# A change to a kernel

A Trainium2 kernel in raw Bass. Each change is traced through the code before it is run; then its result is given, and at the end why.

## The inputs

From the reference program:

~~~python
D_MODEL = 1024
BATCH = 1
SEQ = 512
DEPTH = 2
HG_HEADS = 4
HG_DIM = 128
HG_WIDTH = HG_HEADS * HG_DIM
HG_CHUNK = 64
NSA_HEADS = 8
NSA_KV_HEADS = 2
NSA_GROUP = NSA_HEADS // NSA_KV_HEADS
NSA_DIM = 64
NSA_WIDTH = NSA_HEADS * NSA_DIM
NSA_KV_WIDTH = NSA_KV_HEADS * NSA_DIM
CMP_LEN = 32
CMP_STRIDE = 16
CMP_HIDDEN = 256
SLC_LEN = 64
SLC_TOP = 16
SLC_QBLOCK = 32
WINDOW = 512
SWA_QBLOCK = 128
N_BRANCH = 3
MIX_WIDTH = HG_WIDTH + NSA_WIDTH
D_FF = ((8 * D_MODEL + 3 * 256 - 1) // (3 * 256)) * 256
ROPE_THETA = 10000.0
RMS_EPS = 1e-6
NEG = -1e30
FORCED_SCORE = 1e9
IN_SPLITS = (HG_WIDTH, HG_WIDTH, HG_WIDTH, HG_WIDTH, NSA_WIDTH,
             NSA_KV_WIDTH, NSA_KV_WIDTH, NSA_KV_WIDTH, NSA_KV_WIDTH, NSA_KV_WIDTH, NSA_KV_WIDTH,
             NSA_HEADS * N_BRANCH)
IN_WIDTH = sum(IN_SPLITS)
IN_SPLIT_POINTS = tuple(int(v) for v in np.cumsum(IN_SPLITS)[:-1])
DEPTH_2 = 1
HEAD_DIM = 64
FOX_HEADS = 8
FOX_WIDTH = FOX_HEADS * HEAD_DIM
DIFF_HEADS = 4
def setup_inputs(seed=0):
    out = dict(first_inputs(seed))
    for name, value in second_inputs(seed + 1).items():
        if name != "x":
            out[name + "_2"] = value
    return out
def setup_inputs(seed=0):
    import zlib
    import numpy as np
    out = dict(_drawn_inputs(seed))
    spreads = {}
    factors = {'hg_lb_logits': 5.621,
     'q_gain': 4.261,
     'k_gain': 4.115,
     'cmp_pe_k': 3.168,
     'g_mix_2': 3.455,
     'b_fgate_2': 4.58,
     'lambda_q2_2': 3.255,
     'lambda_k2_2': 8.0,
     'g_diff_sub_2': 7.875,
     'g_cross_2': 8.0,
     'g_mem_2': 8.0,
     'g_ffn_2': 2.915,
     'b_group_2': 8.0,
     'b_expert_2': 8.0,
     'g_final_2': 2.757}
    for name, (base, spread) in spreads.items():
        noise = np.random.default_rng([zlib.crc32(name.encode()), seed]).standard_normal(out[name].shape)
        drawn = base * np.exp(spread * noise) if base else spread * noise
        out[name] = __import__('jax').numpy.asarray(drawn.astype(out[name].dtype))
    for name, factor in factors.items():
        out[name] = (out[name] * factor).astype(out[name].dtype)
    return out
~~~

## The kernel

This version passes the check below. Parts that the changes do not touch are left out, as marked.

~~~python
from contextlib import ExitStack
import numpy as np
import concourse.bass as bass
from concourse import mybir
F32 = mybir.dt.float32
F32R = mybir.dt.float32r
BF16 = mybir.dt.bfloat16
I32 = mybir.dt.int32
ALU = mybir.AluOpType
ACT = mybir.ActivationFunctionType
AX = mybir.AxisListType
P = 128
T = 512
D = 1024
# ... lines 15 to 18 left out
CMP_N = (T - 32) // 16 + 1
FF = 2816
FFC = FF // P
RING = 4
MEM = 256
# ... lines 24 to 32 left out
T_CMP = 26
# ... lines 34 to 68 left out
    sc=72, mx=72, p=72, rc=32, ps=64, tr=72, pt=72, pv=36,
# ... lines 70 to 74 left out
def build(nc, ring_w, xT_in, cols_in, misc_in, tabs_in, masks_in, par_in, sel_in, pos_in, memT_in, gfin_in,
          w_gate, w_up, w_down, hm_dram, y_dram, out):
    ctx = ExitStack()
    with ctx:
        def sb(name, shape, dt=F32):
            return ctx.enter_context(nc.sbuf_tensor(name, shape, dt))
        PS = ctx.enter_context(nc.psum_tensor("PS", [P, 8, 512], F32))
# ... lines 82 to 90 left out
        ring = sb("ring", [P, RING, 1024])
# ... lines 92 to 105 left out
        lnb = sb("lnb", [P, T])
# ... lines 107 to 126 left out
        mixT = at_(3584, 8, T)
# ... lines 128 to 142 left out
        woh = [arena_r[:, 9728 + T * k:9728 + T * k + T] for k in range(4)]
        wol = [xl[:, 2 + k, :] for k in range(4)]
# ... lines 145 to 155 left out
        weight = dict(G=(arena[:, 8192:12288], arena[:, 0:4096]), U=(arena[:, 12288:16384], arena[:, 4096:8192]),
                      D=(arena[:, 16384:20480], xraw[:, KO * T:]))
# ... lines 158 to 166 left out
        ftmp = sb("ftmp", [P, 2, T])
# ... lines 168 to 172 left out
        one = sb("one", [P, 1])
        gtmp = sb("gtmp", [P, 8 * P])
        xs, = aliased(F32R, ("xs", [P, 2, 2, T]))
        qgn = sb("qgn", [P, 4, T])
        first_down = (whi_f[:, :, :].rearrange("p a b -> p (a b)"), qgn[:, :, :].rearrange("p a b -> p (a b)"))
        qg, qnb = qgn[:, 0:2, :], qgn[:, 2:4, :]
        rrs = sb("rrs", [P, 2, T])
        rstd = rrs[:, 0, :]
# ... lines 181 to 187 stand in the diff
        kcr = sb("kcr", [P, 32])
        nmx = sb("nmx", [P, 4, 4])
        Lt = sb("Lt", [P, 2, 24])
# ... lines 191 to 193 left out
        mixtok = ftmp[:, 0, :]
# ... lines 195 to 197 left out
        sems = {k: ctx.enter_context(nc.semaphore(k)) for k in EV}
        slot = [ctx.enter_context(nc.semaphore(f"slot{i}")) for i in range(RING)]
# ... lines 200 to 264 left out
        def nth(name, l, n):
            return l * EV[name] + (n + CREDIT.get(name, 0))
# ... lines 267 to 300 left out
        def causal_item(kind, qt, q, kk, pv, L, extra=()):
# ... lines 302 to 369 left out
        NSA = nsa_items()
# ... lines 371 to 376 left out
        def evicted(s):
            return s // NSA_QT if s >= 0 and s % NSA_QT == NSA_QT - 1 and s < len(NSA) else None
# ... lines 379 to 385 stand in the diff
            return part[0] if part and part[1] == 3 else None
        def gate_parts(it):
# ... lines 388 to 398 left out
        def _(sp):
# ... lines 400 to 404 left out
            def load_tiles(first, end):
                with sp.Fori(first // RING, end // RING) as i:
                    for s in range(RING):
                        sp.wait_ge(sems["tile"], i * RING + (s + 1))
                        sp.dma_start(ring[:, s, :], ring_w[i * RING + s]).then_inc(slot[s], 16)
# ... lines 410 to 419 left out
            def load(w, i, u, e, h, free=False):
# ... lines 421 to 423 left out
                src = {"G": w_gate, "U": w_up, "D": w_down}[w][e]
                sp.dma_start(weight[w][u % 2][:, half], src[:, half]).then_inc(MS["w" + w][2 * (u % 2) + h], 16)
# ... lines 426 to 471 left out
        def _(pool):
            def split(base, t, second=None):
# ... lines 474 to 482 left out
                                        ).then_inc(sems["split"], 1)
            def unsplit(base, t):
                pool.wait_ge(slot[t % RING], base * (16 // RING) + 16 * (t // RING + 1))
                pool.wait_ge(sems["split"], base + t)
                pool.sem_inc(sems["whi"], 1)
                pool.sem_inc(sems["split"], 1)
            def decayed(l, h, half):
# ... lines 490 to 492 left out
                for j in range(LEVELS)[4 * half:4 * half + 4]:
                    w = 64 >> j
                    e = E[:, j, :].rearrange("p (n two w) -> p n two w", two=2, w=w)
                    kv = kT[:, h, :].rearrange("p (n two w) -> p n two w", two=2, w=w)
# ... lines 497 to 576 left out
        def _(act_e):
# ... lines 578 to 582 left out
            def norm_rstd(l, n, hn, m, mem=False):
                ln_exp_tables()
                w = MEM if mem else T
                for c in range(KO):
                    if hn is not None:
                        act_e.wait_ge(sems["h"], nth("h", l, 8 * hn + c + 1 - 8))
                    if mem:
                        if c >= 2:
                            act_e.wait_ge(sems["sqsum"], nth("sqsum", l, c))
                        dst, src = sq2[:, c % 2, 0:w], memn[:, c, :]
                    else:
                        dst, src = sqe[:, c, :], xT[:, c, :]
# ... lines 595 to 600 left out
                if m is not None:
                    for c in range(KO):
                        act_e.wait_ge(sems["xr"], nth("xr", l, 8 * m + c + 1))
                        nc.scalar.activation(xh[:, c, :], xr[:, c, :], ACT.Identity).then_inc(sems["xh"], 1)
            def late_norm(l):
# ... lines 606 to 612 left out
                nc.scalar.activation(lnb[:, :], PS[:, 4, :], ACT.Ln, bias=eps[:, 0:1]).then_inc(a_ch, 1)
                act_e.wait_ge(a_ch, a_step())
                nc.scalar.activation(rstd[:, :], lnb[:, :], ACT.Exp, scale=-0.5).then_inc(sems["rstd"], 1)
# ... lines 616 to 619 left out
            def head_squares(l, h):
                if h >= 2:
                    act_e.wait_ge(sems["hst"], nth("hst", l, h - 1))
                nc.scalar.activation(sq2[:, h % 2, :], mixT[:, h, :], ACT.Square).then_inc(sems["hsq"], 1)
# ... lines 624 to 631 left out
            def evac(l, t):
                act_e.wait_ge(sems["tile"], nth("tile", l, tile_of(t) + 1))
                src = PS[:, t % 2, :]
# ... lines 635 to 647 left out
            def step(l, kind, i):
# ... lines 649 to 655 left out
                elif kind == "gate_h":
                    ln_exp_tables()
                    act_e.wait_ge(sems["f"], nth("f", l, i + 1))
                    nc.scalar.activation(ftmp[:, i % 2, :], ftmp[:, i % 2, :], ACT.Ln).then_inc(sems["ln"], 1)
# ... lines 660 to 670 left out
                elif kind == "hi" and i == 3:
                    act_e.wait_ge(sems["tile"], nth("tile", l, T_HI + 4))
                    for st in range(4):
                        nc.scalar.activation(Vh[:, st, :], PS[:, 2 + st, :], ACT.Identity).then_inc(sems["vh"], 1)
                elif kind == "v" and i == 1:
                    act_e.wait_ge(sems["tile"], nth("tile", l, T_V + 2))
                    act_e.wait_ge(sems["dbuild"], nth("dbuild", l, 2))
                    for half in range(2):
                        nc.scalar.activation(Vn[:, 2 * half:2 * half + 2, :],
                                             PS[:, 2 + half, :].rearrange("p (a b) -> p a b", b=256), ACT.Identity
                                             ).then_inc(sems["vn"], 1)
                elif kind == "rs":
                    n = T if i < 6 else CMP_N
                    ln_exp_tables()
                    act_e.wait_ge(sems["stat"], nth("stat", l, i + 1))
# ... lines 686 to 692 stand in the diff
                                         ).then_inc(sems["rrstd"], 1)
                elif kind == "gatem":
                    act_e.wait_ge(sems["gatem"], nth("gatem", l, 1))
                    tables["set"] = None
                    act_e.wait_ge(sems["kqexp"], nth("kqexp", l, 4))
                    nc.scalar.activation(ftmp[0:24, 0, :], PS[0:24, 0, :], ACT.Sigmoid).then_inc(sems["gate"], 1)
                elif kind == "gatet":
                    act_e.wait_ge(sems["gatet"], nth("gatet", l, 1))
                    nc.scalar.activation(gates[:, :, :], PS[:, 0, :].rearrange("p (a b) -> p a b", b=P)[:, :, 0:24],
                                         ACT.Identity).then_inc(sems["gates"], 1)
                elif kind == "qs":
                    act_e.wait_ge(sems["rope"], nth("rope", l, i + 1))
# ... lines 705 to 712 left out
                elif kind == "ks":
                    act_e.wait_ge(sems["rope"], nth("rope", l, 4 + i + 1))
# ... lines 715 to 720 left out
                elif kind == "cmph":
                    act_e.wait_ge(sems["tile"], nth("tile", l, T_CMP + 4 * i + 4))
# ... lines 723 to 725 left out
                elif kind == "cmpo":
                    act_e.wait_ge(sems["kc"], nth("kc", l, 1))
                    rope_evac(l, 6, PS[:, 1, 0:CMP_N], CMP_N).then_inc(sems["kce"], 1)
                elif kind == "ket":
                    act_e.wait_ge(sems["ket"], nth("ket", l, i + 1))
                    nc.scalar.activation(keT[:, i, :, :], PS[:, 5 - i % 2, :].rearrange("p (a b) -> p a b", b=P),
                                         ACT.Identity).then_inc(sems["kec"], 1)
                elif kind == "state":
                    act_e.wait_ge(sems["osum"], nth("osum", l, i + 1))
                    nc.scalar.activation(mixT[:, 0:4, i * P:(i + 1) * P],
                                         PS[:, 6 + i % 2, :].rearrange("p (a b) -> p a b", b=P),
                                         ACT.Identity).then_inc(sems["oc"], 1)
                elif kind == "hn":
                    ln_exp_tables()
                    if i == 0:
                        act_e.wait_ge(sems["oc"], nth("oc", l, 4))
# ... lines 742 to 745 left out
                    if i >= 1:
                        act_e.wait_ge(sems["hrs"], nth("hrs", l, i))
                    if i >= 2:
                        act_e.wait_ge(sems["hn"], nth("hn", l, i - 1))
# ... lines 750 to 759 stand in the diff
                    def body(j):
                        for u in range(2):
                            act_e.wait_ge(sems["scaled"], l * (2 * FFC) + j * 4 + (2 * u + 1))
                            act_e.wait_ge(sems["act"], l * FFC + j * 2 + (u + 1))
                            nc.scalar.activation(sq2[:, u, :], ftmp[:, u, :], ACT.Silu).then_inc(sems["silu"], 1)
# ... lines 765 to 767 left out
            def step2(kind, i):
# ... lines 769 to 778 left out
                elif kind == "feat":
                    act_e.wait_ge(sems["tile"], nth("tile", l, tile2_of(i) + 1))
                    src = PS[:, i % 2, :]
# ... lines 782 to 785 left out
                    elif i < 16:
                        r = i - 8
                        act_e.wait_ge(sems["rope"], nth("rope", l, max(r - 1, 0)))
# ... lines 789 to 794 left out
                elif kind == "flog":
# ... lines 796 to 799 left out
                    nc.scalar.activation(qg[0:8, 0, :], lnb[0:8, :], ACT.Abs).then_inc(a_ch, 1)
# ... lines 801 to 805 left out
                elif kind == "tok":
                    t0, nt, dst, sem = TOK2[i]
# ... lines 808 to 810 left out
                    for st in range(n):
                        nc.scalar.activation(buf[:, st, :], PS[:, 2 + st, 0:w], ACT.Identity).then_inc(sems[sem], 1)
                elif kind == "sel":
                    act_e.wait_ge(sems["rope"], nth("rope", l, 8))
                    act_e.dma_start(sel, sel_in).then_inc(sems["sel"], 16)
                elif kind == "selr":
                    act_e.wait_ge(sems["sel"], 16)
                    nc.scalar.activation(sel_r, sel, ACT.Identity).then_inc(sems["act_once"], 1)
# ... lines 819 to 829 left out
            def gate_evac(l, n):
                i = 18 + n // 4
                act_e.wait_ge(sems["tile"], nth("tile", l, tile2_of(i) + 1))
                nc.scalar.activation(sga[:, i - 18, :], PS[:, 2, :], ACT.Identity).then_inc(sems["evac"], 1)
            def attend_nsa(l):
                ln_exp_tables()
                for s in range(len(NSA) + NSA_V + 1):
                    it = item_at(NSA, s)
                    if it:
# ... lines 839 to 842 left out
                        if it["kind"] == "cmp":
                            ins = nc.scalar.activation(Pr8[k % 8][:, 0:P], Pr8[k % 8][:, 0:P], ACT.Exp)
                        else:
                            ins = nc.scalar.activation(Pr8[k % 8][:, 0:n], PS[:, NSA_BANKS[k % 3], 0:n], ACT.Exp,
# ... lines 847 to 852 stand in the diff
                        act_e.wait_ge(sems["rc"], nth("rc", l, it["f"] // 2 + 1))
                        nc.scalar.activation(Pr8[k % 8][:, 0:n], Pr8[k % 8][:, 0:n], ACT.Identity,
                                             scale=Rc[:, it["f"] % 8:it["f"] % 8 + 1]).then_inc(sems["ps"], 1)
                    qt = evicted(s - NSA_V)
                    if qt is not None:
                        act_e.wait_ge(sems["pv"], nth("pv", l, 9 * (qt + 1)))
                        nc.scalar.activation(oth[:, :, qt * P:qt * P + P],
                                             PS[:, 5 + (qt + 1) % 2, :].rearrange("p (j t) -> p j t", t=P),
                                             ACT.Identity).then_inc(sems["yh"], 1)
            def attend(l, items):
                ln_exp_tables()
                for s in range(len(items) + 5):
                    if items is BL2:
# ... lines 866 to 868 left out
                        for c in late_chunks(items[s] if s < len(items) else None):
# ... lines 870 to 872 left out
                            nc.scalar.activation(xh[:, c, done], y_mix[c], ACT.Identity).then_inc(sems["yh"], 1)
# ... lines 874 to 910 left out
            nc.scalar.activation(lnb[0:36, :], PS[0:36, 0, :], ACT.Identity).then_inc(MS["lgs"], 1)
# ... lines 912 to 916 left out
            for g in range(16):
# ... lines 918 to 921 left out
                dst = (hmt[qt] if g < 8 else xtok[:, qt, :])[:, half * T:half * T + T]
                nc.scalar.activation(dst, PS[:, 4 + g % 4, :], ACT.Identity).then_inc(MS["te"], 1)
# ... lines 924 to 928 left out
            def xgt_a(i, u):
                act_e.wait_ge(MS["xt"], lin(i, u, 1, 1))
                act_e.wait_ge(MS["gm"], lin(i, u, 2, -2))
                nc.scalar.activation(xgT[u % 2], turned[:, :, 0:TB], ACT.Identity).then_inc(MS["xea"], 1)
# ... lines 933 to 964 left out
        def _(v):
# ... lines 966 to 981 left out
            def step(l, kind, i):
# ... lines 983 to 1009 left out
                elif kind == "scan":
# ... lines 1011 to 1020 left out
                    kv = kdb[:, i % 2, :].rearrange("p (c t) -> p c t", t=P)
# ... lines 1022 to 1054 left out
                elif kind == "rs":
                    n = T if i < 6 else CMP_N
                    v.wait_ge(sems["rrstd"], nth("rrstd", l, i + 1))
                    if i >= 2:
                        v.wait_ge(sems["rope"], nth("rope", l, i - 1))
                    nc.vector.tensor_tensor(qnb[:, i % 2, 0:n], qg[:, i % 2, 0:n], rrs[:, i % 2, 0:n], ALU.mult
                                            ).then_inc(sems["qn"], 1)
                elif kind == "rr":
                    n = T if i < 6 else CMP_N
                    cs, sn = (cos, sin) if i < 6 else (cos[:, 31::16], sin[:, 31::16])
                    dst = qr[:, i, :] if i < 4 else kr[:, i - 4, :] if i < 6 else kcr[:, 0:CMP_N]
# ... lines 1066 to 1072 stand in the diff
                    nc.vector.tensor_tensor(dst, gtmp[:, 0:n], gtmp[:, T:T + n], ALU.add).then_inc(sems["rope"], 1)
                    v.wait_ge(sems["rope"], nth("rope", l, i + 1))
                elif kind == "dbuild":
                    v.wait_ge(sems["evac"], nth("evac", l, 19 + i))
                    for part in range(2):
                        for g in range(2):
                            for hf in range(2):
                                src = craw[64 * g:64 * g + 64, i, :].rearrange("p (s j two) -> p s j two", j=8, two=2)
                                pc = C_PE + 32 * i + 16 * hf + 8 * part
                                pe = lcol[64 * g:64 * g + 64, pc:pc + 8].unsqueeze(1).broadcast_to([64, 32, 8])
                                dst = DB[64 * hf:64 * hf + 64, i, part, g, :].rearrange("p (s j) -> p s j", j=8)
                                ins = nc.vector.tensor_tensor(dst, src[:, :, :, hf], pe, ALU.add)
                    ins.then_inc(sems["dbuild"], 1)
                elif kind == "cmpo":
                    v.wait_ge(sems["vc"], nth("vc", l, 1))
                    for j in range(4):
                        rows = slice(32 * j, 32 * j + CMP_N)
                        ins = nc.vector.tensor_copy(VC[rows, :, j, :],
                                                    PS[rows, 0, P:2 * P].rearrange("p (g d) -> p g d", d=64))
                    ins.then_inc(sems["vcc"], 1)
                elif kind == "ql":
                    v.wait_ge(sems["qh"], nth("qh", l, i + 1))
                    for g in range(2):
                        own, other = slice(64 * g, 64 * g + 64), slice(64 - 64 * g, 128 - 64 * g)
                        ins = nc.vector.tensor_tensor(qst[i][g][other, :], qr[own, i, :], qst[i][g][own, :], ALU.subtract)
                    ins.then_inc(sems["ql"], 1)
                elif kind == "kl":
                    v.wait_ge(sems["kh"], nth("kh", l, i + 1))
                    for g in range(2):
                        own = slice(64 * g, 64 * g + 64)
                        for rows in (own, slice(64 - 64 * g, 128 - 64 * g)):
                            ins = nc.vector.tensor_tensor(kst[i][g][1][rows, :], kr[own, i, :], kst[i][g][0][own, :],
                                                          ALU.subtract)
                    ins.then_inc(sems["kl"], 1)
# ... lines 1107 to 1125 left out
                elif kind == "hn":
                    v.wait_ge(sems["hrs"], nth("hrs", l, i + 1))
# ... lines 1128 to 1131 left out
                    nc.vector.tensor_tensor(mixT[:, i, :], mixT[:, i, :], sgT[:, i, :], ALU.mult
                                            ).then_inc(sems["hn"], 1)
# ... lines 1134 to 1137 left out
                elif kind == "ffn":
                    def hidden_pair(j):
                        v.wait_ge(sems["rstd"], nth("rstd", l, 2))
                        for u in range(2):
                            v.wait_ge(sems["tile"], l * T_LAYER + j * 4 + (T_FFI + 2 * u + 1 + RING))
                            nc.vector.tensor_tensor(ftmp[:, u, :], PS[:, 2 * u, :], rstd, ALU.mult
                                                    ).then_inc(sems["scaled"], 1)
                            v.wait_ge(sems["tile"], l * T_LAYER + j * 4 + (T_FFI + 2 * u + 2 + RING))
# ... lines 1146 to 1160 left out
                    with v.Fori(1, FFC // 2) as j:
                        v.wait_ge(sems["act"], nth("act", l, FFC))
                        for u in range(2):
                            v.wait_ge(sems["tile"], l * T_LAYER + j * 2 + (T_FFO + u - 1 + RING))
# ... lines 1165 to 1170 left out
            def step2(kind, i):
                l = DEPTH
                if kind == "norm":
                    n = NORMS2[i][0]
                    v.wait_ge(sems["rstd"], nth("rstd", l, n + 1))
                    for c in range(KO):
                        g = (M_MIX, M_MEM, M_CROSS, M_FFN)[i] + c
                        buf, src, w = (xr, xT, T) if i in (0, 2) else (memn, memn, MEM) if i == 1 else (xn, xT, T)
# ... lines 1179 to 1243 left out
                elif kind == "rr":
# ... lines 1245 to 1247 left out
                    dst = dq[:, i, :] if i < 4 else dk[:, i - 4, :]
# ... lines 1249 to 1251 left out
                    nc.vector.tensor_tensor(dst, gtmp[:, 0:T], gtmp[:, T:2 * T], ALU.add).then_inc(sems["rope"], 1)
                    v.wait_ge(sems["rope"], nth("rope", l, i + 1))
# ... lines 1254 to 1358 left out
            def cmp_scaled(l, it):
                k, g = it["k"], it["g"]
                pr = Pr8[k % 8][:, 0:P].rearrange("p (h n) -> p h n", n=32)
                tot, fac = Lt[:, 0, 8 + 4 * g:12 + 4 * g], Rc[:, 8 + 4 * g:12 + 4 * g]
                v.wait_ge(sems["p"], nth("p", l, k + 1))
                nc.vector.tensor_reduce(tot, pr, AX.X, ALU.add).then_inc(v_ch, 1)
# ... lines 1365 to 1375 left out
            def attend_nsa(l):
                for s in range(len(NSA) + NSA_V + 2):
                    it = item_at(NSA, s)
                    if it:
                        k, n = it["k"], it["n"]
                        v.wait_ge(sems["sc"], nth("sc", l, k + 1))
                        if it["kind"] == "cmp":
# ... lines 1383 to 1387 left out
                            nc.vector.tensor_tensor(
                                Pr8[k % 8][:, 0:P].rearrange("p (h n) -> p h n", n=32), scores,
                                nmx[:, k % 4, :].unsqueeze(2).broadcast_to([P, 4, 32]), ALU.subtract
                            ).then_inc(sems["mx"], 1)
# ... lines 1392 to 1401 stand in the diff
                        cmp_scaled(l, it)
                    elif it and it["k"] % 2:
# ... lines 1404 to 1420 left out
                    if qt is not None:
                        v.wait_ge(sems["yh"], nth("yh", l, qt + 1))
                        cols = slice(qt * P, qt * P + P)
                        nc.vector.tensor_tensor(otl[:, :, cols], PS[:, 5 + (qt + 1) % 2, :].rearrange(
                            "p (j t) -> p j t", t=P), oth[:, :, cols], ALU.subtract).then_inc(sems["ofree"], 1)
            def attend(l, items, combine):
                for s in range(len(items) + LAG_V):
# ... lines 1428 to 1430 left out
                        v.wait_ge(sems["sc"], nth("sc", l, k + 1))
# ... lines 1432 to 1436 left out
                    if it:
# ... lines 1438 to 1442 left out
                        if it["kind"] == "mix":
                            src = PS[:, 3 + t % 2, 0:n].rearrange("p (a b) -> p a b", b=P)
# ... lines 1445 to 1462 left out
                                ins = nc.vector.tensor_copy(it["dst"], src)
# ... lines 1464 to 1479 left out
            def small_parts(value, n):
                nc.vector.tensor_copy(wsm[:, 0, 0:n], value).then_inc(v_ch, 1)
                v.wait_ge(v_ch, v_step())
                nc.vector.tensor_tensor(wsm[:, 1, 0:n], value, wsm[:, 0, 0:n], ALU.subtract).then_inc(v_ch, 1)
# ... lines 1484 to 1503 left out
            v.sem_inc(sems["rope"], 1)
# ... lines 1505 to 1529 left out
            gm, gs, prm, v1, v2, dd = (rt[:, 16 + 4 * j:20 + 4 * j] for j in (0, 2, 3, 4, 5, 1))
# ... lines 1531 to 1734 left out
        def _(pe):
            mm = nc.tensor.matmul
# ... lines 1737 to 1756 left out
            def step(l, kind, i):
                if kind == "feat":
                    t = tile_of(i)
                    pe.wait_ge(sems["split"], nth("split", l, t + 1))
                    pe.wait_ge(sems["evac"], nth("evac", l, i - 1))
                    feature_major(l, PS[:, i % 2, :], t, 0 if i == 0 else None).then_inc(sems["tile"], 1)
                elif kind == "hi":
                    if i == 0:
                        pe.wait_ge(sems["at"], nth("at", l, 16))
                    pe.wait_ge(sems["split"], nth("split", l, T_HI + i + 1))
# ... lines 1767 to 1772 left out
                elif kind == "v":
                    if i == 0:
                        pe.wait_ge(sems["vh"], nth("vh", l, 2))
                    pe.wait_ge(sems["split"], nth("split", l, T_V + i + 1))
# ... lines 1777 to 1786 left out
                elif kind == "gram":
# ... lines 1788 to 1794 left out
                    for j in range(LEVELS):
                        mm(PS[:, b + j // 4, (j % 4) * P:(j % 4) * P + P], E[:, j, t], E[:, j, t],
                           start=True, stop=True)
                    mm(PS[:, b + 1, 3 * P:4 * P], kT[:, h, t], qT[:, h, t], start=True, stop=True
                       ).then_inc(sems["gram"], 1)
                elif kind == "rs":
                    n = T if i < 6 else CMP_N
                    if i < 6:
                        pe.wait_ge(sems["evac"], nth("evac", l, 12 + i + 1))
# ... lines 1804 to 1816 stand in the diff
                    for c in range(KO):
                        ins = mm3(PS[:, 0, :], [wsm[:, j, 24 * c:24 * c + P] for j in range(2)],
                                  (xh[:, c, :], xl[:, c, :]), start=(c == 0), stop=(c == 7))
                    ins.then_inc(sems["gatem"], 1)
                elif kind == "gatet":
                    pe.wait_ge(sems["gate"], nth("gate", l, 1))
# ... lines 1823 to 1848 stand in the diff
                    w2k, w2v = misc[:, 192:320], misc[:, 320:448]
                    for g in range(2):
                        for hc in range(2):
                            ins = mm(PS[64 * g:64 * g + 64, 1, 0:CMP_N], w2k[:, 64 * hc:64 * hc + 64],
                                     hid[:, 0, hc, CMP_N * g:CMP_N * g + CMP_N], start=(hc == 0), stop=(hc == 1))
                    ins.then_inc(sems["kc"], 1)
                    for j in range(4):
                        for g in range(2):
                            for hc in range(2):
                                ins = mm(PS[32 * j:32 * j + CMP_N, 0, P + 64 * g:P + 64 * g + 64],
                                         hid[:, 1, hc, CMP_N * g:CMP_N * g + CMP_N], w2v[:, 64 * hc:64 * hc + 64],
                                         start=(hc == 0), stop=(hc == 1))
                    ins.then_inc(sems["vc"], 1)
                elif kind == "ket":
                    if i == 0:
                        pe.wait_ge(sems["qk"], nth("qk", l, 4))
# ... lines 1865 to 1870 left out
                elif kind == "state":
                    if i == 0:
                        pe.wait_ge(sems["kec"], nth("kec", l, 3))
                        pe.wait_ge(sems["rope"], nth("rope", l, 6))
# ... lines 1875 to 1877 left out
                    if i >= 2:
                        pe.wait_ge(sems["oc"], nth("oc", l, i - 1))
# ... lines 1880 to 1885 left out
                    for h in range(4):
                        o = PS[:, 6 + i % 2, h * P:h * P + P]
                        ins = mm(o, Vh[:, i, h * P:h * P + P], AT[:, 4 * h + i, :], start=True, stop=(i == 0))
                        if i:
                            ins = mm(o, Sst[:, h, :], qT[:, h, i * P:i * P + P], start=False, stop=True)
                    ins.then_inc(sems["osum"], 1)
                elif kind == "hn":
# ... lines 1893 to 1895 left out
                    if i >= 2:
                        pe.wait_ge(sems["hrs"], nth("hrs", l, i - 1))
# ... lines 1898 to 1910 stand in the diff
                        out_part(l, 7, k, 7)
                    pe.wait_ge(sems["pt"], nth("pt", l, EV["pt"]))
# ... lines 1913 to 1917 left out
                elif kind == "ffn":
                    for u in range(4):
                        pe.wait_ge(sems["split"], nth("split", l, T_FFI + u + 1))
                        feature_major(l, PS[:, u, :], T_FFI + u, 8 if u == 0 else None).then_inc(sems["tile"], 1)
                        if u == 1:
                            pe.wait_ge(sems["sqadd"], nth("sqadd", l, 2))
                            mm(PS[:, 4, :], ones_d, sq8[:, 0, :], start=True, stop=True).then_inc(sems["sqsum"], 1)
                    with pe.Fori(1, FFC // 2) as j:
                        for u in range(4):
                            t = T_FFI + u
                            pe.wait_ge(sems["split"], l * T_LAYER + j * 4 + (t + 1))
# ... lines 1929 to 1936 left out
                    with pe.Fori(0, 4) as j:
                        for u in range(4):
                            t = T_FFO + 1 + u
                            pe.wait_ge(sems["split"], l * T_LAYER + j * 4 + (t + 1))
# ... lines 1941 to 1946 left out
            def step2(kind, i):
# ... lines 1948 to 1957 left out
                elif kind == "feat":
                    t = tile2_of(i)
                    pe.wait_ge(sems["split"], nth("split", l, t + 1))
# ... lines 1961 to 1974 left out
                elif kind == "tok":
# ... lines 1976 to 1983 left out
                    for q in range(nt):
                        pe.wait_ge(sems["split"], nth("split", l, t0 + q + 1))
                        for k in range(per):
                            ko = per * q + k
                            for st in range(n):
                                o, toks, of = PS[:, 2 + st, 0:w], slice(st * P, st * P + P), slice(k * w, k * w + w)
# ... lines 1990 to 1998 left out
                    pe.wait_ge(sems["rope"], nth("rope", l, i))
# ... lines 2000 to 2006 left out
                    pe.wait_ge(sems["rope"], nth("rope", l, 8))
# ... lines 2008 to 2011 left out
                elif kind == "merge":
# ... lines 2013 to 2015 left out
                    for c in range(8):
                        pe.wait_ge(sems["split"], nth("split", l, B_AB + c + 1))
# ... lines 2018 to 2047 left out
            def kouter_pair(l, t, k, first, second, buf=None):
                buf = k % 2 if buf is None else buf
                halves = ((whi[:, t % 2, :], t, buf), (second, t + 1, 1 - buf))
                for j, c in PAIR:
                    hi, w, b = halves[j]
                    if c == 0:
                        pe.wait_ge(sems["split"], nth("split", l, w + 1))
                        pe.wait_ge(sems["xs"], nth("xs", l, k + j + 1))
                    of = slice(c * P, c * P + P)
# ... lines 2057 to 2062 left out
            def kouter(l, wait_t, t, k, first, last, chunks=range(8), buf=None):
                if wait_t is not None:
                    pe.wait_ge(sems["split"], nth("split", l, wait_t + 1))
# ... lines 2066 to 2079 left out
                    ins = nc.tensor.transpose(PS[:, 3 + t % 2, b * P:b * P + P], it["src"][:, b * P:b * P + P], ident)
                ins.then_inc(sems["tr"], 1)
            def scores(l, its, nb):
# ... lines 2083 to 2085 left out
                for it in its:
                    lo, hi, lhsT, rhs = it["sc"][0]
                    ins = mm(PS[:, it["k"] % nb, lo:hi], lhsT, rhs, start=True, stop=(len(it["sc"]) == 1),
                             skip_group_check=True)
                    if len(it["sc"]) == 1:
                        ins.then_inc(sems["sc"], 1)
                for it in its:
                    for j, (lo, hi, lhsT, rhs) in enumerate(it["sc"][1:]):
                        ins = mm(PS[:, it["k"] % nb, lo:hi], lhsT, rhs, start=False, stop=(j == len(it["sc"]) - 2),
                                 skip_group_check=True)
                        if j == len(it["sc"]) - 2:
# ... lines 2097 to 2102 stand in the diff
                    ins = mm(PS[:, NSA_BANKS[k % 3], lo:hi], lhsT, rhs, start=(j == 0), stop=(j == len(it["sc"]) - 1),
                             skip_group_check=True)
                ins.then_inc(sems["sc"], 1)
            def turn_nsa(l, it):
# ... lines 2107 to 2113 left out
                for b in range(it["nb"]):
                    ins = nc.tensor.transpose(PS[:, 3 + k % 2, b * P:b * P + P], Pr8[k % 8][:, b * P:b * P + P], ident)
                ins.then_inc(sems["tr"], 1)
            def pv_pair(l, one, two):
                pe.wait_ge(sems["pt"], nth("pt", l, two["k"] + 1))
                qt, first = one["qt"], one["k"] % NSA_QT == 0
                if first and qt >= 2:
                    pe.wait_ge(sems["ofree"], nth("ofree", l, qt - 1))
                n = len(one["pv"])
                for i in range(n):
                    for it in (one, two):
                        o, w, b = it["pv"][i]
                        ins = mm(o, w, PT4[it["k"] % 4][:, b * P:b * P + P], start=first and i == 0,
                                 stop=it["k"] % NSA_QT >= NSA_QT - 2 and i == n - 1, skip_group_check=True)
                ins.then_inc(sems["pv"], 1)
            def attend_nsa(l):
                for s in range(len(NSA) + NSA_V):
# ... lines 2131 to 2136 stand in the diff
                    it = item_at(NSA, s - NSA_V)
                    if it and it["k"] % 2:
                        pv_pair(l, NSA[it["k"] - 1], it)
                    part = out_parts(item_at(NSA, s))
                    if part:
                        out_part(l, *part, 2)
# ... lines 2143 to 2146 left out
            def mix_part(l, c, j):
                t = T_WO + 4 + c // 2
                if c % 2 == 0 and j == 0:
                    pe.wait_ge(sems["split"], nth("split", l, t + 1))
                of = (c % 2 * 4 + j) * P
# ... lines 2152 to 2190 left out
            def out_part(l, c, k, bank):
                t = T_WO + c // 2
                if k == 0:
                    pe.wait_ge(sems["split"], nth("split", l, t + 1))
                    if bank == 2 and c:
                        pe.wait_ge(sems["wadd"], nth("wadd", l, c))
                of = (c % 2 * 4 + k) * P
# ... lines 2198 to 2203 left out
            def gate_part(l, n):
                i, q = 18 + n // 4, n % 4
                t = tile2_of(i)
                if q == 0:
                    pe.wait_ge(sems["split"], nth("split", l, t + 1))
# ... lines 2209 to 2245 left out
            for g in range(16):
# ... lines 2247 to 2251 left out
                src = xn if g < 8 else xT
# ... lines 2253 to 2269 left out
            def gate_up(i, u):
                pe.wait_ge(MS["xea"], lin(i, u, 1, 1))
                pe.wait_ge(MS["hm"], lin(i, u, 1, 0))
                for h in range(2):
                    pe.wait_ge(MS["wG"][2 * (u % 2) + h], (i + u // 2) * 16 + 16)
                    pe.wait_ge(MS["wU"][2 * (u % 2) + h], (i + u // 2) * 16 + 16)
                    for c in range(4 * h, 4 * h + 4):
                        of = slice(T * c, T * c + T)
# ... lines 2278 to 2281 left out
            def turn_h(i, u):
                pe.wait_ge(MS["hm"], lin(i, u, 1, 1))
                pe.wait_ge(MS["hc"], lin(i, u, 1, 0))
# ... lines 2285 to 2288 left out
            def down(i, u, quarters=range(4), bank=5):
                pe.wait_ge(MS["hc"], lin(i, u, 1, 1))
# ... lines 2291 to 2326 left out
def steps(text):
    return [(w.rstrip("0123456789"), int(w[len(w.rstrip("0123456789")):])) for w in text.split()]
PE_STEPS = steps(
# ... lines 2330 to 2347 stand in the diff
TOK2 = [(B_FV, 4, "fv", "fv"), (B_DV, 4, "dv", "dv"), (B_CV, 2, "cv", "cv")]
STEPS2 = (
    [("norm", 0), ("feat", 0), ("feat", 1), ("lam", 0), ("angles", 0)] + [("feat", i) for i in range(2, 7)]
    + [("trig", 0), ("feat", 7), ("flog", 0), ("tok", 0)]
    + [("feat", 8), ("feat", 9), ("rr", 0)]
    + [x for i in range(10, 16) for x in (("feat", i), ("rr", i - 9))] + [("tok", 1), ("rr", 7)]
# ... lines 2354 to 2368 left out
        hq, hf, hi, hg, nq, kc, vc, ks, vs, kw, vw = (w[:, o:o + n] for o, n in (
            (0, 512), (512, 512), (1024, 512), (1536, 512), (2048, 512), (2560, 128), (2688, 128), (2816, 128),
            (2944, 128), (3072, 128), (3200, 128)))
# ... lines 2372 to 2522 left out
~~~

## The check

Each version is built for the chip and then run in the instruction-level simulator with its race detector on. The run must end, and the outputs must be finite and agree with the reference within bounds. A version can fail by a data race, a semaphore race, a deadlock, NaN or inf, wrong values, a read of memory that it has not written, or a refusal by the build. The simulator fills memory that was never written with NaN and refuses most reads of bytes that still belong to an earlier tile.

## Change 1, to the kernel above

~~~diff
--- before.py
+++ after.py
@@ -181,7 +181,7 @@
         hsb = (rrs[:, 0, :], rrs[:, 1, :])
         Pr = (rrs[:, 0, :], rrs[:, 1, :], lnb)
         PTs = (sq2[:, 0, :], sq2[:, 1, :])
-        Pr8 = Pr + (ftmp[:, 0, :], ftmp[:, 1, :], qgn[:, 0, :], qgn[:, 1, :], qgn[:, 2, :])
+        Pr8 = (ftmp[:, 0, :], ftmp[:, 1, :], rrs[:, 1, :], qgn[:, 1, :], qgn[:, 3, :], rrs[:, 0, :], lnb, qgn[:, 0, :])
         PT4 = PTs + (gtmp[:, 0:T], gtmp[:, T:2 * T])
         DB = ekb[:, :, :].rearrange("p (v a) (g s) -> p v a g s", a=2, g=2)
         hid = sb("hid", [P, 2, 2, 62])
@@ -379,7 +379,7 @@
         def banks(items):
             return 3 if items is CROSS else 2
         def out_parts(it):
-            n = (it["k"] if it else 0) - 2
+            n = (it["k"] if it else 0) - 4
             return (n // 5, n % 5) if 0 <= n < 30 and n % 5 < 4 else None
         def out_done(it):
             part = out_parts(it)
@@ -686,7 +686,7 @@
                     act_e.wait_ge(sems["rrstd"], nth("rrstd", l, i))
                     if i == 6:
                         act_e.wait_ge(sems["hn"], nth("hn", l, 4))
-                    src = PS[:, 6, 0:n] if i < 6 else PS[:, 1, 256:256 + n]
+                    src = PS[:, 6, 0:n] if i < 6 else PS[:, 5, 256:256 + n]
                     nc.scalar.activation(lnb[:, 0:n], src, ACT.Ln, bias=eps[:, 0:1]).then_inc(a_ch, 1)
                     act_e.wait_ge(a_ch, a_step())
                     nc.scalar.activation(rrs[:, i % 2, 0:n], lnb[:, 0:n], ACT.Exp, scale=-0.5
@@ -750,10 +750,6 @@
                     nc.scalar.activation(lnb[:, :], PS[:, 2 + i % 2, :], ACT.Ln, bias=eps[:, 0:1]).then_inc(a_ch, 1)
                     act_e.wait_ge(a_ch, a_step())
                     nc.scalar.activation(rrs[:, i % 2, :], lnb[:, :], ACT.Exp, scale=-0.5).then_inc(sems["hrs"], 1)
-                elif kind == "wh":
-                    for k in range(4):
-                        act_e.wait_ge(sems["hn"], nth("hn", l, k + 1))
-                        nc.scalar.activation(woh[k], mixT[:, k, :], ACT.Identity).then_inc(sems["wh"], 1)
                 elif kind == "attention":
                     attend_nsa(l)
                 elif kind == "ffn":
@@ -847,6 +843,11 @@
                                                        bias=nmx[:, k % 4, 0:1],
                                                        accum_out=Lt[:, 0, it["f"] % 8:it["f"] % 8 + 1])
                         ins.then_inc(sems["p"], 1)
+                    if 1 <= s <= 4:
+                        act_e.wait_ge(sems["hn"], nth("hn", l, s))
+                        nc.scalar.activation(woh[s - 1], mixT[:, s - 1, :], ACT.Identity).then_inc(sems["wh"], 1)
+                    if s == 1:
+                        step(l, "rs", 6)
                     it = item_at(NSA, s - 2)
                     if it and it["kind"] == "full":
                         k, n = it["k"], it["n"]
@@ -1066,7 +1067,7 @@
                     v.wait_ge(sems["rot"], nth("rot", l, i + 1))
                     if i == 6:
                         v.wait_ge(sems["dbuild"], nth("dbuild", l, 2))
-                    src = PS[:, 7, 0:n] if i < 6 else PS[:, 1, 384:384 + n]
+                    src = PS[:, 7, 0:n] if i < 6 else PS[:, 5, 384:384 + n]
                     nc.vector.tensor_tensor(gtmp[:, 0:n], src, sn, ALU.mult)
                     nc.vector.tensor_tensor(gtmp[:, T:T + n], qnb[:, i % 2, 0:n], cs, ALU.mult).then_inc(v_ch, 1)
                     v.wait_ge(v_ch, v_step())
@@ -1392,10 +1393,16 @@
                         else:
                             nc.vector.tensor_reduce(nmx[:, k % 4, 0:1], PS[:, NSA_BANKS[k % 3], 0:n], AX.X, ALU.max,
                                                     negate=True).then_inc(sems["mx"], 1)
-                        if k < 4:
+                        if s == 1:
+                            step(l, "cmpo", 0)
+                        elif s == 2:
+                            step(l, "rs", 6)
+                        elif s == 6:
+                            step(l, "rr", 6)
+                        if 2 <= s < 6:
                             v.wait_ge(sems["tile"], nth("tile", l, T_V + 2))
-                            v.wait_ge(sems["wh"], nth("wh", l, k + 1))
-                            nc.vector.tensor_tensor(wol[k], mixT[:, k, :], woh[k], ALU.subtract
+                            v.wait_ge(sems["wh"], nth("wh", l, s - 1))
+                            nc.vector.tensor_tensor(wol[s - 2], mixT[:, s - 2, :], woh[s - 2], ALU.subtract
                                                     ).then_inc(sems["wl"], 1)
                     it = item_at(NSA, s - 1)
                     if it and it["kind"] == "cmp":
@@ -1804,13 +1811,13 @@
                     else:
                         pe.wait_ge(sems["kce"], nth("kce", l, 1))
                     pe.wait_ge(sems["rrstd"], nth("rrstd", l, i))
-                    dst = PS[:, 6, 0:n] if i < 6 else PS[:, 1, 256:256 + n]
+                    dst = PS[:, 6, 0:n] if i < 6 else PS[:, 5, 256:256 + n]
                     mm(dst, ones_64, sq2[:, i % 2, 0:n], start=True, stop=True).then_inc(sems["stat"], 1)
                 elif kind == "rr":
                     n = T if i < 6 else CMP_N
                     pe.wait_ge(sems["qn"], nth("qn", l, i + 1))
                     pe.wait_ge(sems["rope"], nth("rope", l, i))
-                    dst = PS[:, 7, 0:n] if i < 6 else PS[:, 1, 384:384 + n]
+                    dst = PS[:, 7, 0:n] if i < 6 else PS[:, 5, 384:384 + n]
                     mm(dst, rotm, qnb[:, i % 2, 0:n], start=True, stop=True).then_inc(sems["rot"], 1)
                 elif kind == "gatem":
                     pe.wait_ge(sems["evac"], nth("evac", l, 19))
@@ -1823,26 +1830,25 @@
                     for qt in range(QT):
                         ins = nc.tensor.transpose(PS[:, 0, qt * P:qt * P + P], ftmp[:, 0, qt * P:qt * P + P], ident)
                     ins.then_inc(sems["gatet"], 1)
-                elif kind == "cmph":
+                elif kind == "cmpt":
                     if i == 0:
                         pe.wait_ge(sems["evac"], nth("evac", l, 20))
-                    else:
+                    elif i == 4:
                         pe.wait_ge(sems["gates"], nth("gates", l, 1))
-                    pe.wait_ge(sems["dbuild"], nth("dbuild", l, i + 1))
-                    for pr in range(16):
-                        t = T_CMP + 4 * i + pr // 4
-                        if pr % 4 == 0:
-                            pe.wait_ge(sems["split"], nth("split", l, t + 1))
+                    kv, q = i // 4, i % 4
+                    if q == 0:
+                        pe.wait_ge(sems["dbuild"], nth("dbuild", l, kv + 1))
+                    pe.wait_ge(sems["split"], nth("split", l, T_CMP + i + 1))
+                    for pr in range(4 * q, 4 * q + 4):
                         part, j = pr // 8, pr % 8
-                        rhs = DB[:, i, part, :, :].rearrange("p g (s j) -> p g s j", j=8)[
+                        rhs = DB[:, kv, part, :, :].rearrange("p g (s j) -> p g s j", j=8)[
                             :, :, part:part + CMP_N, j]
                         for hc in range(2):
                             of = 2 * CMP_N * hc
-                            ins = mm(PS[:, 1 - i, of:of + 2 * CMP_N],
-                                     ring[:, t % RING, (pr % 4) * 256 + hc * P:(pr % 4) * 256 + hc * P + P],
+                            w = (pr % 4) * 256 + hc * P
+                            ins = mm(PS[:, 1 - kv, of:of + 2 * CMP_N], ring[:, (T_CMP + i) % RING, w:w + P],
                                      rhs, start=(pr == 0 and hc == 0), stop=(pr == 15), skip_group_check=True)
-                        if pr % 4 == 3:
-                            ins.then_inc(sems["tile"], 1)
+                    ins.then_inc(sems["tile"], 1)
                 elif kind == "cmpo":
                     pe.wait_ge(sems["hid"], nth("hid", l, 2))
                     pe.wait_ge(sems["params"], nth("params", l, 2))
@@ -1898,13 +1904,8 @@
                     mm(PS[:, 2 + i % 2, :], ones_h, sq2[:, i % 2, :], start=True, stop=True).then_inc(sems["hst"], 1)
                 elif kind == "attention":
                     pe.wait_ge(s_tab, 32)
-                    pe.wait_ge(sems["hrs"], nth("hrs", l, 4))
                     pe.wait_ge(sems["s"], nth("s", l, 3))
                     pe.wait_ge(sems["oc"], nth("oc", l, 4))
-                    pe.wait_ge(sems["ql"], nth("ql", l, 4))
-                    pe.wait_ge(sems["kl"], nth("kl", l, 2))
-                    pe.wait_ge(sems["vcc"], nth("vcc", l, 1))
-                    pe.wait_ge(sems["rope"], nth("rope", l, 7))
                     attend_nsa(l)
                 elif kind == "wout":
                     for k in range(4):
@@ -2097,6 +2098,13 @@
                             ins.then_inc(sems["sc"], 1)
             def nsa_scores(l, it):
                 k = it["k"]
+                if k < 8 and k % 2 == 0:
+                    pe.wait_ge(sems["ql"], nth("ql", l, k // 2 + 1))
+                if k in (0, 10):
+                    pe.wait_ge(sems["kl"], nth("kl", l, k // 10 + 1))
+                if k == 8:
+                    pe.wait_ge(sems["rope"], nth("rope", l, 7))
+                    pe.wait_ge(sems["vcc"], nth("vcc", l, 1))
                 if k >= 3:
                     pe.wait_ge(sems["p"], nth("p", l, k - 2))
                 for j, (lo, hi, lhsT, rhs) in enumerate(it["sc"]):
@@ -2131,6 +2139,10 @@
                     it = item_at(NSA, s)
                     if it:
                         nsa_scores(l, it)
+                    if s == 0:
+                        step(l, "rs", 6)
+                    elif s == 4:
+                        step(l, "rr", 6)
                     it = item_at(NSA, s - NSA_T)
                     if it:
                         turn_nsa(l, it)
@@ -2330,18 +2342,18 @@
     "norm0 feat0 feat1 feat2 feat3 feat4 feat5 feat6 feat7 feat8 gram0 gram1 feat9 gram2 gram3 feat10 "
     "feat11 feat12 rs0 gram4 gram5 feat13 gram6 gram7 feat14 feat15 rs1 rs2 rr0 feat16 gram8 gram9 rr1 rs3 "
     "gram10 gram11 feat17 rr2 feat18 feat19 gatem0 gram12 rr3 gram13 rs4 gram14 gram15 rs5 hi0 rr4 hi1 hi2 "
-    "hi3 rr5 v0 ket0 ket1 ket2 state0 gatet0 state1 v1 state2 state3 cmph0 hn0 hn1 cmph1 hn2 hn3 cmpo0 rs6 "
-    "rr6 attention0 wout0 norm1 ffn0")
+    "hi3 rr5 v0 v1 ket0 ket1 ket2 state0 gatet0 cmpt0 state1 cmpt1 state2 cmpt2 state3 cmpt3 cmpt4 hn0 cmpt5 hn1 "
+    "cmpt6 hn2 cmpt7 hn3 cmpo0 attention0 wout0 norm1 ffn0")
 ACT_STEPS = steps(
     "norm0 feat0 gate_h0 feat1 feat2 feat3 decay0 feat4 feat5 feat6 gate_h1 gate_h2 gate_h3 feat7 feat8 "
     "feat9 scan0 decay1 feat10 scan1 feat11 feat12 rs0 scan2 feat13 decay2 feat14 rs1 rs2 feat15 feat16 "
-    "rs3 decay3 feat17 feat18 scan3 gatem0 rs4 rs5 hi3 feat19 qs0 ket0 ket1 ket2 state0 qs1 state1 qs2 state2 v1 "
-    "gatet0 state3 ks0 qs3 hn0 hn1 cmph0 ks1 cmph1 hn2 hn3 cmpo0 rs6 wh0 attention0 norm1 ffn0")
+    "rs3 decay3 feat17 feat18 scan3 feat19 gatem0 rs4 rs5 qs0 qs1 qs2 hi3 v1 ket0 ket1 ket2 ks0 state0 gatet0 qs3 "
+    "state1 ks1 state2 state3 hn0 hn1 cmph0 hn2 hn3 cmph1 cmpo0 attention0 norm1 ffn0")
 DVE_STEPS = steps(
     "norm0 gate_h0 gate_h1 scan0 decay0 scan1 gate_h2 gate_h3 gram0 gram1 decay1 gram2 gram3 qk0 gram4 "
     "vczero0 gram5 scan2 decay2 gram6 rs0 gram7 rs1 qk1 scan3 rr0 rs2 gram8 gram9 rr1 decay3 rr2 rs3 "
-    "gram10 gram11 gram12 gram13 gram14 gram15 rs4 rr3 qk2 qk3 rs5 rr4 dbuild0 rr5 ql0 state0 state1 ql1 dbuild1 "
-    "ql2 state2 hn0 kl0 hn1 ql3 kl1 hn2 hn3 rs6 cmpo0 rr6 attention0 wout0 norm1 ffn0")
+    "gram10 gram11 gram12 gram13 gram14 gram15 rs4 rr3 qk2 qk3 rs5 rr4 dbuild0 dbuild1 rr5 ql0 ql1 ql2 "
+    "state0 state1 kl0 state2 ql3 kl1 hn0 hn1 hn2 hn3 attention0 wout0 norm1 ffn0")
 def tile2_of(f):
     return f if f < 8 else f + 4 if f < 16 else f + 8 if f < 18 else f + 10 if f < 34 else B_CQ + f - 34
 NORMS2 = [(0, 0, 0), (1, None, None), (2, 1, 1), (3, 2, None)]
~~~

### Trace

1. Hunks in order.
- `Pr8` reordered: slots 0..7 = ftmp0, ftmp1, rrs1, qgn1, qgn3, rrs0, lnb, qgn0.
- `out_parts` offset 2 → 4.
- ACT `rs` 6 reads bank 5, columns 256:287, instead of bank 1.
- ACT `wh` step removed; its `hn` waits move into `attend_nsa`.
- ACT `attend_nsa`: `woh[s-1]` at s=1..4, `rs6` at s=1.
- DVE `rr` 6 reads bank 5, columns 384:415.
- DVE `attend_nsa`: `cmpo0` at s=1, `rs6` at s=2, `rr6` at s=6, `wol` at s=2..5.
- PE `rs6` and `rr6` write bank 5.
- PE `cmph` split into eight `cmpt` steps.
- PE `attention` loses its waits on `hrs` 4, `ql` 4, `kl` 2, `vcc` 1, `rope` 7.
- `nsa_scores` gains `ql`, `kl`, `rope`, `vcc` waits by k.
- PE `attend_nsa`: `rs6` at s=0, `rr6` at s=4.
- The three step lists are reordered.

2. `cmpt`. For i=0..7, kv=i//4 and q=i%4, so pr runs 4q..4q+3. The tile is T_CMP+i, equal to the old T_CMP+4·kv+pr//4. There is one `tile` increment per step, eight in all. ACT `cmph` i waits for T_CMP+4i+4, met after cmpt3 and cmpt7. cmpt0 writes bank 1 with `start` at pr=0, hc=0. The steps between (state1..3) write `PS[:, 6 + i % 2]`; the hn steps between cmpt4..7 write banks 2 and 3. No printed foreign `start` lands in an open bank.

3. Bank 0 before cmpt4. gatet0 writes it, ACT reads it and increments `gates`, and cmpt4 waits `gates` 1. That wait orders the pair.

4. v1 moved up on PE and ACT. ACT v1 waits `dbuild` 2; DVE dbuild1 waits `evac` 20, from ACT feat19, now before gatem0. No cycle. PE hn0/hn1 write banks 2 and 3, which ACT v1 reads. PE state2 waits `oc` 1, from ACT state0, which follows v1 on the ACT queue.

5. Deadlock test of the moved chain.
- PE s=0: scores 0 (`ql` 1, `kl` 1, both before DVE attention), then rs6 waits `kce` 1 from ACT cmpo0, before ACT attention. `stat` 7 follows.
- ACT s=1: p1, woh0, rs6 waits `stat` 7 and `hn` 4, gives `rrstd` 7.
- DVE s=1: mx1, cmpo0 waits `vc` 1. DVE s=2: mx2, rs6 waits `rrstd` 7, gives `qn` 7.
- PE s=4: scores 4 waits `p` 2, then rr6 waits `qn` 7, gives `rot` 7.
- DVE s=6 first waits `sc` 7. Scores 5 and 6 need `p` 3 and 4 and `ql` 4, none of which needs `rope` 7. rr6 then gives `rope` 7.
- PE scores 8 waits `rope` 7.
- DVE s=2 `wol[0]` waits `wh` 1 from ACT s=1.
Every wait is met by an earlier step of another queue.

6. `Pr8` against rs6 and rr6 buffers. rs6 uses lnb, rrs0, `qg[:,0]`=qgn0, `qnb[:,0]`=qgn2, sq2[0]. qgn2 has left `Pr8`, so DVE rr6 may read it at s=6. Slot 5 (rrs0) is written at k=5, slot 7 (qgn0) at k=7; DVE rs6 reads both at s=2. ACT's Exp 5 needs nmx from mx5, which DVE issues at s=5, after rs6. Slot 6 (lnb) is last read by ACT rs6, with `rrstd` 7 → `qn` 7 → mx6 in between. Slot 2 (rrs1) is last read by DVE hn3; ACT waits `hn` 4 in rs6 at s=1, before s=2. These close; the ACT waits at 839 to 842 are left out.

7. `PT4`. Slot 0 is sq2[0], read by PE rs6 at s=0; pt0 follows PE's later transpose of item 0. Slots 2 and 3 are gtmp, and DVE rr6 writes `gtmp[:, 0:31]` and `gtmp[:, 512:543]` at s=6. Do pt2 or pt3 sit there then? That depends on NSA_T, NSA_V and lines 1404 to 1420, which are left out. If pt2 is copied by s≤5, rr6 overwrites it before or during `pv_pair(2,3)`; if later, rr6 has ended through its own `rope` wait. Open.

8. Bank 5. `pv` for qt writes bank 5+(qt+1)%2: qt0 → 6, qt1 → 5. EV sc=72 over four query tiles gives 18 items a tile, so bank 5 is next written from k=18, after the `rope` 7 wait at k=8. rs6 write → ACT read → `rrstd` 7 → `qn` 7 → rr6 write is chained. Earlier reader ACT ket0/ket2 precedes `kce`.

9. The removed `vcc` wait. DVE cmpo0 reads `PS[rows, 0, P:2 * P]`, columns 128:256 of bank 0, now at s=1, after mx1. PE scores k write `PS[:, NSA_BANKS[k % 3], lo:hi]`. The value of `NSA_BANKS` is left out; the printed attention uses banks 2 (`out_part(l, *part, 2)`), 3/4 (transposes), 5/6 (pv), which leaves 0, 1 and 7 for three score banks. So one of k=0,1,2 writes bank 0, and these have no `p` wait.
- Bank 0 at k=0 or 1: DVE waits `sc` k+1 before cmpo0, so the scores are ordered first and overwrite the compressed values or leave columns 128:256 alone, depending on n. k=3 or 4 then rewrites it after `p` 1 or 2, which depend on mx0 or mx1 only, both before cmpo0. That write has no order with cmpo0's read.
- Bank 0 at k=2: scores 2 waits `ql` 2 and nothing from DVE s=1; PE rs6 waits only ACT. The write is unordered with the read.
The Trainium skill, PSUM page, states that a TensorE write and a VectorE read in one bank and quadrant collide even at disjoint columns. Is there an order for k=2 in lines 2131 and on? None is printed. Correction to the first case: with bank 0 at k=2, no chain exists; with k=1, `p` 2 needs mx1, issued before cmpo0, so no chain either.

10. Bank 1. ACT cmpo0 reads `PS[:, 1, 0:31]` and increments `kce`. PE scores 0 is issued before rs6's `kce` wait; scores 1 and 2 after it. If NSA_BANKS[0] is 1, this races; if 7, it closes through `oc` 4 and `s` 3. Undecided.

11. The removed `hrs` 4 wait. Banks 2 and 3 are read by ACT hn2/hn3, which precede cmpo0 and `kce` on the FIFO queue; PE writes them only after s=0. `out_parts` k=4 gives (0,0), k=32 gives (5,3); six chunks as before. `wl` waits at 2198 to 2203 are left out.

12. Weighing. No deadlock and no illegal operand were found. Bank 0 is read by DVE cmpo0 inside the loop while PE writes scores with the only `vcc` wait at k=8; on each assignment of bank 0 among the score banks an unordered pair results. This rests on bank 0 being a score bank, inferred by elimination. The gtmp overlap of step 7 is a second possible race. The forecast is a data race, most likely on bank 0.

Verdict before the run: it fails with a data race (chance of passing: 27 in 100).

### Result

The version failed with a data race.

~~~text
PsumBankConflict: PSUM bank conflict (core 0): DVE READ(PS) and the earlier PE WRITE(PS) both use PSUM bank 0, partitions 0-31, and nothing orders them: the earlier instruction is PE instruction #996 and engine DVE is only synchronized with PE instructions through #990.
Prior Instruction I-8181 :  PE Matmult out=[dt.float32@PS_set:[[4096, 128], [1, 128]]] in=[dt.bfloat16@maskb_set+128:[[2056, 128], [1, 128]], dt.bfloat16@maskb_set:[[2056, 128], [1, 128]]] start_tensor_calc=False stop_tensor_calc=True tile_size=(128, 128) tile_position=(0, 0)  update:S[sc]++1
Current Instruction I-4225 : DVE TensorCopy wait:S[vc]>=R[DVE_tmp_4222] out=[dt.float32@arena_set+19968:[[20480, 31], [256, 2], [1, 64]]] in=[dt.float32@PS_set+128:[[4096, 31], [1, 128]]] 
~~~

## Trying a fix

Step 9 of the trace found this fault: DVE `TensorCopy` I-4225 is `cmpo0`, and PE I-8181, #996, is a later bank 0 score with `sc`, beyond the #990 that DVE has reached. The `vcc` wait at `k == 8` is too late. Moved to `k == 2`, it serves either bank assignment.

~~~diff
--- before.py
+++ after.py
@@ -2103,7 +2103,8 @@
                 if k in (0, 10):
                     pe.wait_ge(sems["kl"], nth("kl", l, k // 10 + 1))
+                if k == 2:
+                    pe.wait_ge(sems["vcc"], nth("vcc", l, 1))
                 if k == 8:
                     pe.wait_ge(sems["rope"], nth("rope", l, 7))
-                    pe.wait_ge(sems["vcc"], nth("vcc", l, 1))
                 if k >= 3:
                     pe.wait_ge(sems["p"], nth("p", l, k - 2))
~~~

DVE waits for `sc` 2 before `cmpo0`, which orders scores 0 and 1 before the read; `vcc` 1 now orders scores 2 and all later ones after it. No cycle arises, since `cmpo0` needs only `sc` 2 and `vc` 1, both given earlier by PE. Scores 0 and 1 likely span columns 0:128 and spare the values read. The remaining risk is a hidden race, chiefly `rr6` against `PT4` in `gtmp`, which rests on left-out lines. Chance of passing: 77 in 100.

The patched version failed with a data race.

~~~text
PsumBankConflict: PSUM bank conflict (core 0): DVE READ(PS) and the earlier Activation READ(PS) both use PSUM bank 0, partitions 0-31, and nothing orders them: the earlier instruction is Activation instruction #121 and engine DVE is only synchronized with Activation instructions through #120. Two engines may not access one 2048-byte PSUM bank within the same 32-partition quadrant at the same time, reads included and whether or not their bytes overlap (here partitions 0-127 on Activation and 0-30 on DVE): the bank is one single-ported RAM per partition and the hardware does not arbitrate. On trn2 the NEFF runs to completion and NRT reports TRAINIUM_NC_ERROR_TYPE_PSUM_COLLISION (NRT_EXEC_COMPLETED_WITH_ERR, code 1004), a colliding read can return corrupted data and a colliding Activation or DVE write is mostly dropped; measured for every pairing of a PE write, an Activation read or write and a DVE read or write in one block, clean across quadrants and across banks. Order the two with a semaphore wait, or put them on different banks. (neuron-cc's scheduler fences such pairs, in a pass c
~~~

### A second try, on top of the first

The PE pair is gone, but the first cause fell short by naming PE alone: another reader of bank 0 now shows. DVE's read is likely `cmpo0`, and Activation #121 likely Exp 0 on `NSA_BANKS[0]`; the message is cut before its instruction lines. Scores 0 fill bank 0, DVE gives `mx` 1 at s=0 and ACT starts Exp 0, reading `PS[:, NSA_BANKS[k % 3], 0:n]`. At s=1 DVE waits only `sc` 2 and `vc` 1, then reads bank 0 in `cmpo0`. The added `step(l, "cmpo", 0)` at s=1 set this off. A repair can order `cmpo0` after Exp 0. A `p` 1 wait just before the call does so; Exp 3 is already later, through `mx` 4. No other printed read inside the loop shows this slip.

~~~diff
--- before.py
+++ after.py
@@ -1395,4 +1395,5 @@
                                                     negate=True).then_inc(sems["mx"], 1)
                         if s == 1:
+                            v.wait_ge(sems["p"], nth("p", l, 1))
                             step(l, "cmpo", 0)
                         elif s == 2:
~~~

Exp 0 needs only `mx` 1, given by DVE at s=0, so the new wait closes no cycle. The increment to `p` 2 is on the same engine after the counted one, so the count is safe. Bank 0 then has scores 0, Exp 0, `cmpo0` and scores 3 in one chain. What could still fail is a race hidden later in the run, above all `rr6` against a `PT4` copy in `gtmp`, whose place is left out. Chance of passing: 80 in 100.

The patched version passed the check.

The pass confirms the `p` 1 wait: Exp 0 reads bank 0, a reading that the try took from the left-out `NSA_BANKS`. The two patches together cure both pairs, though they were not run on a chip. "It serves either bank assignment" was false: with bank 0 at k=0, Exp 0 still collided. Given up are the overlaps of the copy with Exp 0 and scores 2; with bank 0 at k=0 and k=3, a `vcc` wait at `k == 3` would likely do, untested.

## Why change 1 failed

The rule comes from the messages and the Trainium skill, PSUM page: two engines in one bank and quadrant collide, even at disjoint columns and even when both read. In the passing kernel the `vcc` wait at the head of PE `attention` held every score matmul, and `cmpo0` preceded the `mx` 1 that releases Exp 0. A chip would raise `PSUM_COLLISION` and could read wrong data when the two overlap.

The trace in hindsight. Step 9 decided the first fault, and it holds; it rested on the left-out `NSA_BANKS`. The runs place bank 0 at k=0, so its case with a rewrite at k=3 is the one that applied. The trace looked at PE writes to that bank and passed over the ScalarE read of scores 0, which the second run showed. Step 10 (bank 1 at k=0) does not arise. Step 7 (gtmp against `PT4`) rested on left-out lines; the patched version leaves `rr` 6 and `PT4` as they were and passes the race detector, so that race is not seen in the simulator. Steps 6 and 11 also leaned on left-out waits.

To carry over. When a wait at the head of a phase is pushed deeper into a loop and a PSUM evacuation moves into that loop, list the bank that the evacuation reads and check against it every matmul issued before the new wait and every other read or write of that bank by another engine, by bank and quadrant rather than by columns.
